# A change to a kernel

A Trainium2 kernel in raw Bass. Each change is traced through the code before it is run; then its result is given, and at the end why.

## The inputs

From the reference program:

~~~python
D_MODEL = 1024
BATCH = 1
SEQ = 256
DEPTH = 1
DEC_BATCH = 1
DEC_SEQ = 64
PAST_LEN = 512
CHUNK = 64
HEAD_DIM = 64
MIX_DIM = D_MODEL
ATT_DIM = MIX_DIM // 2
N_HEADS = ATT_DIM // HEAD_DIM
N_KV_HEADS = max(1, N_HEADS // 4)
Q_PER_KV = N_HEADS // N_KV_HEADS
KV_DIM = N_KV_HEADS * HEAD_DIM
CONV_DIM = MIX_DIM - ATT_DIM
CONV_W = 3
WINDOW = 128
WIN_CHUNKS = WINDOW // CHUNK
IN_DIM = ATT_DIM + 2 * KV_DIM + 3 * CONV_DIM
SPLITS = (ATT_DIM, ATT_DIM + KV_DIM, ATT_DIM + 2 * KV_DIM,
          ATT_DIM + 2 * KV_DIM + CONV_DIM, ATT_DIM + 2 * KV_DIM + 2 * CONV_DIM)
N_EXPERTS = 32
TOP_K = 4
D_FF = D_MODEL
SWIGLU_LIMIT = 7.0
SWIGLU_ALPHA = 1.702
ROW_BLOCK = 128
EPS = 1e-6
NEG = -1e30
kernel_name = 'hybrid_swa_sink_shortconv_moe_stream_step'
_drawn_inputs = setup_inputs
def setup_inputs(seed: int = 0) -> dict:
    key = jax.random.key(seed)
    ks = jax.random.split(key, 19)
    win_cache = min(WINDOW, PAST_LEN)
    def nrm(k, shape, scale=1.0):
        return jax.random.normal(k, shape, jnp.float32) * scale
    return {
        'x_prompt': nrm(ks[0], (BATCH, SEQ, D_MODEL)),
        'x_sample': nrm(ks[1], (DEC_BATCH, DEC_SEQ, D_MODEL)),
        'cache_k': nrm(ks[2], (DEPTH, DEC_BATCH, win_cache, N_KV_HEADS, HEAD_DIM)),
        'cache_v': nrm(ks[3], (DEPTH, DEC_BATCH, win_cache, N_KV_HEADS, HEAD_DIM)),
        'state_conv': nrm(ks[4], (DEPTH, DEC_BATCH, CONV_W - 1, CONV_DIM)),
        'norm1_g': 1.0 + nrm(ks[5], (DEPTH, D_MODEL), 0.1),
        'w_in': nrm(ks[6], (DEPTH, D_MODEL, IN_DIM), D_MODEL ** -0.5),
        'q_norm_g': 1.0 + nrm(ks[7], (DEPTH, HEAD_DIM), 0.1),
        'k_norm_g': 1.0 + nrm(ks[8], (DEPTH, HEAD_DIM), 0.1),
        'sinks': nrm(ks[9], (DEPTH, N_HEADS), 1.0),
        'conv_w': nrm(ks[10], (DEPTH, CONV_W, CONV_DIM), CONV_W ** -0.5),
        'w_out': nrm(ks[11], (DEPTH, MIX_DIM, D_MODEL), MIX_DIM ** -0.5),
        'norm2_g': 1.0 + nrm(ks[12], (DEPTH, D_MODEL), 0.1),
        'w_router': nrm(ks[13], (DEPTH, D_MODEL, N_EXPERTS), D_MODEL ** -0.5),
        'b_router': nrm(ks[14], (DEPTH, N_EXPERTS), 0.01),
        'w_gu': nrm(ks[15], (DEPTH, N_EXPERTS, D_MODEL, 2 * D_FF), D_MODEL ** -0.5),
        'b_gu': nrm(ks[16], (DEPTH, N_EXPERTS, 2 * D_FF), 0.01),
        'w_down': nrm(ks[17], (DEPTH, N_EXPERTS, D_FF, D_MODEL), D_FF ** -0.5),
        'b_down': nrm(ks[18], (DEPTH, N_EXPERTS, D_MODEL), 0.01),
    }
def setup_inputs(seed=0):
    import zlib
    import numpy as np
    out = dict(_drawn_inputs(seed))
    spreads = {}
    factors = {'q_norm_g': 2.719, 'sinks': 8.0, 'b_gu': 8.0, 'b_down': 8.0}
    for name, (base, spread) in spreads.items():
        noise = np.random.default_rng([zlib.crc32(name.encode()), seed]).standard_normal(out[name].shape)
        drawn = base * np.exp(spread * noise) if base else spread * noise
        out[name] = __import__('jax').numpy.asarray(drawn.astype(out[name].dtype))
    for name, factor in factors.items():
        out[name] = (out[name] * factor).astype(out[name].dtype)
    return out
~~~

## The kernel

This version passes the check below. Parts that the changes do not touch are left out, as marked.

~~~python
import itertools
from contextlib import ExitStack
import concourse.bass as bass
from concourse import mybir
ALU = mybir.AluOpType
ACT = mybir.ActivationFunctionType
AX = mybir.AxisListType
F32 = mybir.dt.float32
F32R = mybir.dt.float32r
I32 = mybir.dt.int32
P = 128
CHUNK = 64
HEAD_DIM = 64
TOP_K = 4
# ... lines 15 to 17 left out
CAP = 64
NO_LOGIT = 3.0e38
def hybrid_layer_kernel(nc, x_prompt, x_sample, cache_k, cache_v, state_conv, norm1_g, w_in, q_norm_g,
# ... lines 21 to 23 left out
    SEQ, D = x_prompt.shape[1:]
    DEC = x_sample.shape[1]
# ... lines 26 to 32 left out
    WIN = cache_k.shape[2]
    NE = w_router.shape[2]
    FF = w_down.shape[2]
    KT = D // P
    FT = FF // P
    CT = CONV // P
    TOK = SEQ + DEC
    NT = 3
    TT = [(0, P), (P, P), (2 * P, DEC)]
    HALF = D // 2
# ... lines 43 to 47 left out
    PAIRS = NE // 2
    ROUNDS = -(-TOK // CAP)
    FLAT = 2 * FF
    GUC, DNC = KT, FT * D // FLAT
    CH = GUC + DNC
    FPC = FLAT // D
    RING = 17
# ... lines 55 to 58 left out
    with ctx:
        def sb(name, shape, dt=F32):
            return ctx.enter_context(nc.sbuf_tensor(name, shape, dt))
# ... lines 62 to 75 left out
        def sem(name):
            return ctx.enter_context(nc.semaphore(name))
        ps = ctx.enter_context(nc.psum_tensor("ps", [P, 8, 512], F32))
# ... lines 79 to 97 left out
        xT = [work_region.put(f"xT{b}", KT, 2 * CAP) for b in range(2)]
# ... lines 99 to 128 left out
        ident = sb("ident", [P, P])
        ones = sb("ones", [P, P])
        before = sb("before", [P, P])
# ... lines 132 to 139 left out
        b_rt = sb("b_rt", [P, NE])
        g2 = sb("g2", [P, KT])
        b_guT = sb("b_guT", [P, 2 * FT, NE])
        x = sb("x", [P, NT, D])
        hn = sb("hn", [P, NT, D])
        ckT = sb("ckT", [P, P])
        qk_room = qk_sq[:, :, :].rearrange("p a t -> p (a t)")
        probs = qk_room[:, 0:4 * 256].rearrange("p (b k) -> p b k", b=4)
        cv = qk_room[:, 4 * 256:4 * 256 + UW - (CW - 1)]
        u_out = probsT[0:CW - 1, :, :]
        smx = sb("smx", [P, 8, 4])
# ... lines 151 to 157 stand in the diff
        gates = sb("gates", [P, NT, NE])
        gsum = sb("gsum", [P, NT])
        rank = sb("rank", [P, NT, NE])
        counts = sb("counts", [P, NE], I32)
        most = sb("most", [P, 1])
        most_i = sb("most_i", [P, 1], I32)
        gate_row = sb("gate_row", [P, 1])
        x_in = [sem(f"x_in{t}") for t in range(2)]
        wqkv_in, wch_in, wb_in, wo_in = sem("wqkv_in"), sem("wch_in"), sem("wb_in"), sem("wo_in")
        first_marked = sem("first_marked")
        b_down_in, sink_in, router_in = sem("b_down_in"), sem("sink_in"), sem("router_in")
        vec_in, bias_in, ck_in, cv_in = (sem(n) for n in ("vec_in", "bias_in", "ck_in", "cv_in"))
        chunk_in = [sem(f"chunk_in{q}") for q in range(RING)]
        chunk_used = sem("chunk_used")
        kv_stored = sem("kv_stored")
        y_stored = sem("y_stored")
        zeroed, consts, eps_set, heads_set = sem("zeroed"), sem("consts"), sem("eps_set"), sem("heads_set")
        router_set, conv_pad = sem("router_set"), sem("conv_pad")
        x_sumsq, x_std, x_rstd, x_scaled = (sem(n) for n in ("x_sumsq", "x_std", "x_rstd", "x_scaled"))
        vec_turned, vec_ready = sem("vec_turned"), sem("vec_ready")
        bias_turned, bias_ready = sem("bias_turned"), sem("bias_ready")
        x_turned, xnT_ready = sem("x_turned"), sem("xnT_ready")
        qk_done, qk_squared, head_ss, head_std, head_rstd, qk_ready = (sem(n) for n in (
            "qk_done", "qk_squared", "head_ss", "head_std", "head_rstd", "qk_ready"))
        v_done, v_ready = sem("v_done"), sem("v_ready")
        u_kept, conv_stored, wo_used = sem("u_kept"), sem("conv_stored"), sem("wo_used")
        bch_done, c_copied, u_ready, cv_step, conv_mixed = (sem(n) for n in (
            "bch_done", "c_copied", "u_ready", "cv_step", "conv_mixed"))
        sink_set, scores_done, smx_step, smx_neg, exp_done, probs_ready = (sem(n) for n in (
            "sink_set", "scores_done", "smx_step", "smx_neg", "exp_done", "probs_ready"))
        probs_turned, probsT_ready, att_done, att_mixed = (sem(n) for n in (
            "probs_turned", "probsT_ready", "att_done", "att_mixed"))
        k_turned, k_out_ready, u_turned, u_out_ready = (sem(n) for n in (
            "k_turned", "k_out_ready", "u_turned", "u_out_ready"))
        out_done, h_ready, h_sumsq, h_std, h_rstd, hn_ready = (sem(n) for n in (
            "out_done", "h_ready", "h_sumsq", "h_std", "h_rstd", "hn_ready"))
        h_turned, hT_ready, logits_done = sem("h_turned"), sem("hT_ready"), sem("logits_done")
        fold_set, parts_done, parts_copied = sem("fold_set"), sem("parts_done"), sem("parts_copied")
        router_scaled, counted = sem("router_scaled"), sem("counted")
        route, top_ready, gexp_done, sel_ready, ranked, rank_ready = (sem(n) for n in (
            "route", "top_ready", "gexp_done", "sel_ready", "ranked", "rank_ready"))
        counts_ready = sem("counts_ready")
        rows_moved, round_set = sem("rows_moved"), sem("round_set")
        gates_turned, gatesT_ready = sem("gates_turned"), sem("gatesT_ready")
# ... lines 202 to 207 stand in the diff
        g_copied, u_copied, gu_turned = sem("g_copied"), sem("u_copied"), sem("gu_turned")
        g_biased, g_ready, u_biased, u_clipped, sig_ready, gs_ready, he_ready = (sem(n) for n in (
            "g_biased", "g_ready", "u_biased", "u_clipped", "sig_ready", "gs_ready", "he_ready"))
        yh_ready, yl_ready = sem("yh_ready"), sem("yl_ready")
        scattered, last_but_one, added, y_ready = (sem(n) for n in ("scattered", "last_but_one", "added", "y_ready"))
# ... lines 213 to 233 left out
        def gu_banks(j):
            return ps[:, 0:4, :] if j == 0 else ps[:, 4:8, :]
        def by_feature(banks):
            return banks.rearrange("p a n -> p (a n)").rearrange("p (a f c) -> p a f c", a=2, c=2 * CAP)
        def gathered_banks(j):
            first = 4 if j < 2 else 2
            return ps[:, first:first + 2, :].rearrange("p a n -> p (a n)").rearrange("p (k c) -> p k c", c=2 * CAP)
        Y = ps[:, 2:4, :]
        OT = ps[:, 1, :]
        GT = ps[0:NE, 7, 0:NT * P]
# ... lines 244 to 250 stand in the diff
        for j in range(PAIRS + 1):
            for pair, chunks in ((j, range(GUC)), (j - 1, range(GUC, CH))):
# ... lines 253 to 272 stand in the diff
        def key_window(c):
            if c == SAMPLE:
                return 0, WIN + DEC
            first = max(0, c - WIN // CHUNK)
            return (first % 2) * CHUNK, (c + 1 - first) * CHUNK
        def features(part, f):
# ... lines 279 to 288 stand in the diff
            with eng.If(top > CAP):
                n_reg = eng.alloc_register("n_block_" + str(eng.engine).split(".")[-1])
                eng.reg_mov(n_reg, 1)
                if at_start:
                    at_start()
                with eng.Fori(1, ROUNDS) as q:
                    if each_round:
                        each_round(q)
                    with eng.Fori(0, NE) as e:
                        have = eng.value_load(counts[0:1, bass.ds(e, 1)], min_val=0, max_val=TOK)
                        with eng.If(have > q * CAP):
# ... lines 300 to 306 left out
        def _(sp):
# ... lines 308 to 311 left out
            sp.dma_start(x[:, 0:2, :], x_prompt.rearrange("b (t p) d -> p (b t) d", p=P)).then_inc(x_in[0], 16)
            sp.dma_start(x[0:DEC, 2, :], x_sample[0]).then_inc(x_in[1], 16)
            sp.dma_start(w_qkv[:, :, :], in_dram[:, :, 0:QKV]).then_inc(wqkv_in, 16)
            sp.wait_ge(bias_in, 16)
            sp.wait_ge(sink_in, 16)
            sp.dma_start(w_chc[:, :, :], in_dram[:, :, QKV + CONV:IN_DIM]).then_inc(wch_in, 16)
            sp.dma_start(w_b[:, :, :], in_dram[:, :, QKV:QKV + CONV]).then_inc(wb_in, 16)
# ... lines 319 to 324 left out
            for first, many in LOADS:
                for n in range(first, first + many):
                    if n == FREE_SLOTS:
                        sp.wait_ge(v_done, 1)
                    if n == QKV_SLOTS:
                        sp.wait_ge(bch_done, 3 * CT)
                    if BCH_SLOTS <= n < BCH_SLOTS + MIX // 2 - 1:
                        sp.wait_ge(wo_used, n - BCH_SLOTS + 1)
                    if n == BCH_SLOTS + MIX // 2 - 1:
                        sp.wait_ge(out_done, 2 * NT)
                        sp.wait_ge(u_kept, 2)
# ... lines 336 to 353 stand in the diff
                sp.dma_start(out_rows, x[:, 0:2, :]).then_inc(y_stored, 16)
                sp.dma_start(y_sample[0], x[0:DEC, 2, :]).then_inc(y_stored, 16)
                sp.wait_ge(y_stored, 16 * 6)
            def again(n, e):
                sp.wait_ge(chunk_used, n * CH + ALL - CH)
                for c in range(0, CH, 2):
                    load(e, c, 2, c)
            further_rounds(sp, again, at_end=store_again)
            sp.wait_ge(y_stored, 16 * 4)
            sp.wait_ge(kv_stored, 6 * 16)
            sp.wait_ge(conv_stored, 2 * 16)
        @block.gpsimd
        def _(pool):
            pool.memset(ident[:, :], 0.0).then_inc(zeroed, 1)
# ... lines 368 to 377 left out
            pool.memset(hn[DEC:P, NT - 1, :], 0.0).then_inc(hn_padded, 1)
            pool.memset(x[DEC:P, NT - 1, :], 0.0).then_inc(x_padded, 1)
# ... lines 380 to 382 left out
            pool.dma_start(rows_of(new_k_sample)[0:roll, :], ck_nat[DEC:WIN, :]).then_inc(kv_stored, 16)
            pool.wait_ge(cv_in, 16)
            pool.dma_start(rows_of(new_v_sample)[0:roll, :], cv_nat[DEC:WIN, :]).then_inc(kv_stored, 16)
# ... lines 386 to 389 left out
            pool.dma_start(b_rt[:, :], b_router.to_broadcast([P, NE])).then_inc(router_in, 16)
            pool.dma_start(rows_of(new_v_prompt), v_nat[:, 1, :]).then_inc(kv_stored, 16)
            pool.dma_start(rows_of(new_v_sample)[roll:WIN, :], v_nat[0:DEC, 2, :]).then_inc(kv_stored, 16)
            pool.wait_ge(k_out_ready, 2)
            pool.dma_start(rows_of(new_k_prompt), k_out[:, 0, :]).then_inc(kv_stored, 16)
            pool.dma_start(rows_of(new_k_sample)[roll:WIN, :], k_out[0:DEC, 1, :]).then_inc(kv_stored, 16)
# ... lines 396 to 401 left out
        def _(pe):
            mm = nc.tensor.matmul
# ... lines 404 to 559 left out
            def turn_h(t, out, tiles=range(KT)):
                _, n = TT[t]
# ... lines 562 to 564 left out
            def logit_parts(t):
                _, n = TT[t]
# ... lines 567 to 572 left out
            def logits(t):
                _, n = TT[t]
                pe.wait_ge(parts_copied, NTH_TILE.index(t) + 1)
                mm(LG[t][0:n, :], lg_parts[:, 0:n], fold[:, :], start=True, stop=True).then_inc(logits_done, 1)
            def ranks_first():
# ... lines 578 to 581 left out
                for t in (0, 2):
                    mm(RK_LAST[:, 0, :], ones[:, :], sel[:, t, :], start=(t == 0), stop=False, skip_group_check=True)
            def ranks_last():
                pe.wait_ge(sel_ready, NT)
                mm(RK_LAST[:, 0, :], before[:, :], sel[:, 1, :], start=False, stop=True, skip_group_check=True
                   ).then_inc(ranked, 1)
                for t in range(NT):
                    last = mm(COUNTS, ones[:, :], sel[:, t, :], start=(t == 0), stop=(t == NT - 1),
                              skip_group_check=True)
                last.then_inc(counted, 1)
            def gather(j, half, tiles=range(NT), experts=2, some=slice(None)):
# ... lines 593 to 599 stand in the diff
            pe.wait_ge(att_mixed, NCH)
            pe.wait_ge(conv_mixed, CT)
            project_out(0, 0)
            project_out(0, 1)
# ... lines 604 to 620 left out
            logits(2)
            pe.wait_ge(h_ready, 5)
            turn_h(1, TURNED_HALF[0], range(KT // 2))
            project_out(1, 1, range(MIX // 2, MIX - 1))
            ranks_first()
            project_out(1, 1, range(MIX - 1, MIX))
            pe.wait_ge(first_marked, 1)
            pe.wait_ge(hn_padded, 1)
            pe.wait_ge(hn_ready, 2)
# ... lines 630 to 645 stand in the diff
                for s in range(2):
                    for j in range(CT):
                        last = nc.tensor.transpose(ps[0:CW - 1, 6 + s, j * P:(j + 1) * P], u_last[:, s, j, :],
                                                   ident[:, :])
                last.then_inc(u_turned, 1)
            def turn_gates():
                pe.wait_ge(rank_ready, 1)
                for t in range(NT):
                    last = nc.tensor.transpose(GT[:, t * P:(t + 1) * P], gates[:, t, :], ident[:, :])
                last.then_inc(gates_turned, 1)
            def gate_up(j, k):
                first, second = NTH[(2 * j, k)], NTH[(2 * j + 1, k)]
# ... lines 658 to 665 left out
                even.then_inc(chunk_used, 1)
                odd.then_inc(chunk_used, 1)
            def down(j, m, hid=he, out=Y):
                first, second = NTH[(2 * j, GUC + m)], NTH[(2 * j + 1, GUC + m)]
# ... lines 670 to 679 left out
                even.then_inc(chunk_used, 1)
                odd.then_inc(chunk_used, 1)
            def turn_gu(told, banks):
                for part, copied in enumerate((g_copied, u_copied)):
                    pe.wait_ge(copied, told)
                    for f in range(FT):
                        last = nc.tensor.transpose(by_feature(banks)[:, part, f, :], gu_sb[:, features(part, f)],
                                                   ident[:, :])
                    last.then_inc(gu_turned, 1)
# ... lines 689 to 694 left out
            def scatter(j, u):
                t, half = u // 2, u % 2
                cols = slice(half * HALF, (half + 1) * HALF)
                for y in (y_hi, y_lo):
                    last = mm(ps[:, half, :], ohT[:, t * P:(t + 1) * P], y[:, cols],
                              start=(y is y_hi), stop=(y is y_lo and j != BIASED), skip_group_check=True)
                if j == BIASED:
                    last = mm(ps[:, half, :], gatesT[:, t * P:(t + 1) * P], b_dn[:, cols], start=False, stop=True,
                              skip_group_check=True)
                last.then_inc(scattered, 1)
            def keep_left():
                pe.wait_ge(added, 2 * NT * (PAIRS - 2))
                pe.wait_ge(u_biased, PAIRS)
                pe.wait_ge(x_padded, 1)
                for t in range(NT):
# ... lines 710 to 732 stand in the diff
                            pe.wait_ge(yl_ready, j - 1)
                            if j - 2 == BIASED:
                                pe.wait_ge(gatesT_ready, 1)
                                pe.wait_ge(b_down_in, 16)
                        else:
                            pe.wait_ge(added, 2 * NT * (j - 2) + k - 1)
                        scatter(j - 2, k - 1)
                        scatter(j - 2, k)
                    if k in (3, 5) and j + 1 < PAIRS:
# ... lines 742 to 745 left out
                        gather(j + 1, (k - 3) // 2).then_inc(gathered, 1)
# ... lines 747 to 749 left out
                if j + 1 < PAIRS:
                    pe.wait_ge(xT_front, j + 2)
                    pe.wait_ge(xT_back, j + 2)
                else:
                    pe.wait_ge(yl_ready, j - 1)
                for m in range(DNC):
# ... lines 756 to 758 left out
                    if m == 0:
                        turn_gu(j + 1, gu_banks(j))
                        if j == 1:
                            pe.wait_ge(u_biased, 1)
                        else:
                            pe.wait_ge(added, 2 * NT * (j - 1))
                        turn_oh(j)
            L = PAIRS - 1
# ... lines 767 to 778 stand in the diff
                    if a == FPC - 1:
                        pe.wait_ge(last_in, 32)
                    for half in range(2):
                        f = FT - FPC + a
                        cols = slice(a * D + half * HALF, a * D + (half + 1) * HALF)
                        even = mm(Y_LAST[0:CAP, half, :], he_last[:, f, 0:CAP], ring[:, first % RING, cols],
                                  start=False, stop=(f == FT - 1))
                        odd = mm(Y_LAST[CAP:P, half, :], he_last[:, f, CAP:P], ring[:, second % RING, cols],
                                 start=False, stop=(f == FT - 1))
                        if a == FPC - 1:
                            even.then_inc((front_down, chunk_used)[half], 1)
                            odd.then_inc((front_down, chunk_used)[half], 1)
            pe.wait_ge(he_ready, PAIRS)
            pe.wait_ge(u_biased, PAIRS)
            for m in range(DNC - 1):
                down(L, m, he_last, Y_LAST)
                if m == 0:
                    pe.wait_ge(ohT_ready, L)
                    turn_oh(PAIRS)
                else:
# ... lines 799 to 804 stand in the diff
            down_last()
            for half in range(2):
                pe.wait_ge((front_yh, yh_ready)[half], (1, PAIRS)[half])
# ... lines 808 to 814 stand in the diff
                for half in range(2):
                    gather(PAIRS, half, experts=1).then_inc(gathered, 1)
                turn_oh(n + PAIRS)
                pe.wait_ge(xT_front, n + PAIRS)
                pe.wait_ge(xT_back, n + PAIRS)
                GU = gu_banks(PAIRS)
                for k in range(GUC):
                    pe.wait_ge(chunk_in[k // 2 * 2], n * 16 + 16 * N_LANDED[k // 2 * 2])
                    for c in range(FLAT // 512):
                        last = mm(GU[0:CAP, c, :], xT[0][:, k, 0:CAP], ring[:, k, c * 512:(c + 1) * 512],
                                  start=(k == 0), stop=(k == KT - 1))
                    last.then_inc(chunk_used, 1)
                turn_gu(n + PAIRS, GU)
                pe.wait_ge(he_ready, n + PAIRS)
                for m in range(DNC):
                    pe.wait_ge(chunk_in[GUC + m // 2 * 2], n * 16 + 16 * N_LANDED[GUC + m // 2 * 2])
# ... lines 831 to 836 left out
                    last.then_inc(chunk_used, 1)
                pe.wait_ge(ohT_ready, n + PAIRS)
                pe.wait_ge(yl_ready, n + PAIRS)
                for u in range(2 * NT):
                    t, half = u // 2, u % 2
                    if u >= 2:
                        pe.wait_ge(added, n * 2 * NT + ADDED_LATE + u - 1)
# ... lines 844 to 846 left out
                    last.then_inc(scattered, 1)
            further_rounds(pe, again)
        @block.scalar
        def _(act):
            A = nc.scalar.activation
            rows = vec_rows
            act.dma_start(rows[V_G1:V_G1 + KT, :], norm1_g.rearrange("l (k p) -> (l k) p", p=P)).then_inc(vec_in, 16)
            act.dma_start(rows[V_CONV:V_CONV + CW * CT, :],
                           conv_w.rearrange("l w (c p) -> (l w c) p", p=P)).then_inc(vec_in, 16)
            for g in range(2):
                half = slice(g * HEAD_DIM, (g + 1) * HEAD_DIM)
                act.dma_start(rows[V_QG:V_QG + 1, half], q_norm_g).then_inc(vec_in, 16)
                act.dma_start(rows[V_KG:V_KG + 1, half], k_norm_g).then_inc(vec_in, 16)
            act.dma_start(rows[V_STATE:V_G2, :],
                           state_conv.rearrange("l b r (c p) -> (l b r c) p", p=P)).then_inc(vec_in, 16)
            act.dma_start(rows[V_G2:NV, :], norm2_g.rearrange("l (k p) -> (l k) p", p=P)).then_inc(vec_in, 16)
            act.dma_start(ck_nat[:, :], cache_k[0, 0].rearrange("t h d -> t (h d)")).then_inc(ck_in, 16)
            act.dma_start(cv_nat[:, :], cache_v[0, 0].rearrange("t h d -> t (h d)")).then_inc(cv_in, 16)
            act.dma_start(sink_row[:, :], sinks.to_broadcast([P, NH])).then_inc(sink_in, 16)
# ... lines 866 to 889 left out
            nc.scalar.copy(v_nat[:, 0:2, :].rearrange("p t n -> p (t n)"), ps[:, V_BANK, 0:2 * P]).then_inc(v_ready, 1)
            nc.scalar.copy(v_nat[0:DEC, 2, :], ps[0:DEC, V_BANK, 2 * P:3 * P]).then_inc(v_ready, 1)
            root_head(QT)
            def exps(c):
                off, n = key_window(c)
                act.wait_ge(smx_neg, 2 * (c + 1))
                for b in range(4):
                    A(probs[:, b, off:off + n], SC[:, b, off:off + n], ACT.Exp, bias=smx[:, 2, b:b + 1],
                      scale=HEAD_DIM ** -0.5, accum_out=smx[:, 4, b:b + 1]).then_inc(exp_done, 1)
                A(smx[:, 5, :], smx[:, 3, :], ACT.Exp).then_inc(exp_done, 1)
# ... lines 900 to 909 left out
            for n in range(3 * CT):
                if n % 3 == 0:
# ... lines 912 to 914 left out
                    nc.scalar.copy(c_sb[:, :], ps[:, BCH_BANK[0], 0:TOK]).then_inc(c_copied, 1)
# ... lines 916 to 920 left out
                elif n == 1:
                    act.wait_ge(k_turned, 1)
                    nc.scalar.copy(k_out[:, 0, :], KO[:, 0, :]).then_inc(k_out_ready, 1)
                    nc.scalar.copy(k_out[0:DEC, 1, :], KO[0:DEC, 1, :]).then_inc(k_out_ready, 1)
            act.wait_ge(u_ready, CT)
            for s, at in enumerate((SEQ, UW - (CW - 1))):
                nc.scalar.copy(u_last[:, s, :, :], uT[:, :, at:at + CW - 1]).then_inc(u_kept, 1)
            def square_h(t):
                _, n = TT[t]
# ... lines 930 to 933 left out
                A(junk_h[0:n, :], x[0:n, t, :], ACT.Square, accum_out=st[0:n, 0, t:t + 1]).then_inc(h_sumsq, 1)
            def root_h(t):
                _, n = TT[t]
                act.wait_ge(h_sumsq, NTH_TILE.index(t) + 1)
                A(st[0:n, 1, t:t + 1], st[0:n, 0, t:t + 1], ACT.Sqrt, bias=eps[0:n, :], scale=1.0 / D
                  ).then_inc(h_std, 1)
# ... lines 940 to 946 stand in the diff
                act.wait_ge(parts_done, 4 * (nth + 1))
                if nth:
                    act.wait_ge(logits_done, nth)
                nc.scalar.copy(lg_parts[:, 0:n], LG_PARTS[t][:, 0:n]).then_inc(parts_copied, 1)
            square_h(0)
            act.wait_ge(h_turned, 1)
            nc.scalar.copy(hT[:, :, :], TURNED).then_inc(hT_ready, 1)
# ... lines 954 to 959 left out
            nc.scalar.copy(hT_short[:, :, :], TURNED_SHORT).then_inc(hT_ready, 1)
# ... lines 961 to 963 left out
            nc.scalar.copy(hT[:, 0:KT // 2, :], TURNED_HALF[0]).then_inc(hT_ready, 1)
# ... lines 965 to 968 left out
            def exp_gates():
                act.wait_ge(top_ready, NT)
                for t, (_, n) in enumerate(TT):
                    A(gates[0:n, t, :], lg[0:n, t, :], ACT.Exp, bias=neg_top[0:n, t:t + 1]).then_inc(gexp_done, 1)
            def copy_g(banks):
                nc.scalar.copy(gu_sb[:, 0:FF], banks[:, 0:2, :].rearrange("p a n -> p (a n)")).then_inc(g_copied, 1)
            def sigmoid(told, j):
                act.wait_ge(g_ready, told)
                A(xT[j % 2][:, :, :], ge[:, :, :], ACT.Sigmoid, scale=ALPHA).then_inc(sig_ready, 1)
# ... lines 978 to 982 left out
            for j in range(PAIRS):
                if j == 0:
                    act.wait_ge(gates_turned, 1)
                    nc.scalar.copy(gatesT[:, :], GT).then_inc(gatesT_ready, 1)
                    act.wait_ge(u_turned, 1)
                    for s in range(2):
                        nc.scalar.copy(u_out[:, s, :], ps[0:CW - 1, 6 + s, :]).then_inc(u_out_ready, 1)
                if j >= 1:
                    sigmoid(j, j - 1)
                if j >= 2:
                    act.wait_ge(chunk_used, used_up_to(2 * j - 3, CH - 1))
                    act.wait_ge(scattered, 2 * NT * (j - 2))
                    scale_y(j - 1, Y)
                act.wait_ge(chunk_used, used_up_to(2 * j + 1, GUC - 1))
# ... lines 997 to 1000 left out
            act.wait_ge(chunk_used, used_up_to(NE - 3, CH - 1))
            act.wait_ge(scattered, 2 * NT * (PAIRS - 2))
# ... lines 1003 to 1006 left out
            A(y_hi[:, 0:HALF], Y_LAST[:, 0, :], ACT.Copy, scale=gate_row[:, 0:1]).then_inc(front_yh, 1)
            act.wait_ge(chunk_used, ALL)
            A(y_hi[:, HALF:D], Y_LAST[:, 1, :], ACT.Copy, scale=gate_row[:, 0:1]).then_inc(yh_ready, 1)
            for t, (_, n) in enumerate(TT):
                act.wait_ge(scattered, 2 * NT * (PAIRS - 2) + t + 1)
                nc.scalar.copy(x[0:n, t, 0:HALF], ps[0:n, LAST_BANK[2 * t], :]).then_inc(front_added, 1)
# ... lines 1013 to 1020 stand in the diff
                copy_g(gu_banks(PAIRS))
                sigmoid(n + PAIRS, PAIRS)
                act.wait_ge(chunk_used, n * CH + ALL)
# ... lines 1024 to 1026 left out
        def _(dve):
# ... lines 1028 to 1032 left out
            for g in range(2):
                half = slice(g * HEAD_DIM, (g + 1) * HEAD_DIM)
                V.memset(head_ones[half, half], 1.0).then_inc(heads_set, 1)
            for q in range(P // NE):
                part = slice(q * NE, (q + 1) * NE)
# ... lines 1038 to 1044 stand in the diff
                V.reciprocal(st[0:n, 2, t:t + 1], st[0:n, 1, t:t + 1]).then_inc(x_rstd, 1)
                dve.wait_ge(x_rstd, t + 1)
                V.tensor_scalar(hn[0:n, t, :], x[0:n, t, :], st[0:n, 2, t:t + 1], None, ALU.mult
                                ).then_inc(x_scaled, 1)
# ... lines 1049 to 1052 left out
            for t, (t0, n) in enumerate(TT):
# ... lines 1054 to 1062 left out
            for i in range(1 + QT):
# ... lines 1064 to 1066 left out
                if i == 0:
                    V.scalar_tensor_tensor(out=kT[:, :], in0=ps[:, QK_BANK[i], 0:TOK], scalar=vec[:, V_KG:V_KG + 1],
                                           in1=qk_sq[:, i, :], op0=ALU.mult, op1=ALU.mult).then_inc(qk_ready, 1)
# ... lines 1070 to 1084 left out
            def softmax(c):
# ... lines 1086 to 1092 left out
                V.scalar_tensor_tensor(out=smx[:, 1, :], in0=smx[:, 0, :], scalar=HEAD_DIM ** -0.5, in1=sink[:, :],
                                       op0=ALU.mult, op1=ALU.max).then_inc(smx_step, 1)
                dve.wait_ge(smx_step, S + 2)
                V.tensor_scalar(smx[:, 2, :], smx[:, 1, :], -1.0, None, ALU.mult).then_inc(smx_neg, 1)
# ... lines 1097 to 1104 left out
            def convolve(j):
# ... lines 1106 to 1120 left out
                V.tensor_scalar(cv[:, :], uT[:, j, 0:W], tap(0), None, ALU.mult).then_inc(cv_step, 1)
                dve.wait_ge(cv_step, 3 * j + 2)
                V.scalar_tensor_tensor(out=cv[:, :], in0=uT[:, j, 1:1 + W], scalar=tap(1), in1=cv[:, :],
                                       op0=ALU.mult, op1=ALU.add).then_inc(cv_step, 1)
                dve.wait_ge(cv_step, 3 * j + 3)
                V.scalar_tensor_tensor(out=cv[:, :], in0=uT[:, j, 2:2 + W], scalar=tap(2), in1=cv[:, :],
                                       op0=ALU.mult, op1=ALU.add).then_inc(rows_moved, 1)
# ... lines 1128 to 1146 left out
            def add_h(t, half):
                _, n = TT[t]
# ... lines 1149 to 1152 left out
            def invert_h(t):
                _, n = TT[t]
                dve.wait_ge(h_std, NTH_TILE.index(t) + 1)
                V.reciprocal(st[0:n, 2, t:t + 1], st[0:n, 1, t:t + 1]).then_inc(h_rstd, 1)
            n_route = [0]
            def then(ins):
                n_route[0] += 1
                ins.then_inc(route, 1)
                dve.wait_ge(route, n_route[0])
            def choose(t):
                _, n = TT[t]
                nth = NTH_TILE.index(t)
                dve.wait_ge(logits_done, nth + 1)
                dve.wait_ge(h_rstd, nth + 1)
# ... lines 1167 to 1174 stand in the diff
            def rank_tiles(tiles, src, told):
                dve.wait_ge(ranked, told)
                then(V.scalar_tensor_tensor(out=rank[:, tiles, :], in0=src, scalar=1.0, in1=sel[:, tiles, :],
                                            op0=ALU.add, op1=ALU.mult))
                n = len(range(NT)[tiles])
# ... lines 1180 to 1186 stand in the diff
            add_h(0, 0)
            add_h(0, 1)
            add_h(2, 0)
            add_h(2, 1)
# ... lines 1191 to 1195 left out
            rank_tiles(slice(0, NT, 2), RK[:, :, :], 1).then_inc(first_marked, 1)
            add_h(1, 1)
            dve.wait_ge(h_turned, 4)
            V.tensor_copy(hT[:, KT // 2:KT, :], TURNED_HALF[1]).then_inc(hT_ready, 1)
            invert_h(1)
            choose(1)
            rank_tiles(slice(1, 2), RK_LAST[:, :, :], 2).then_inc(oh_ready, 1)
# ... lines 1203 to 1221 left out
            def mark_gates(told, e, experts=2):
                V.tensor_tensor(
                    ohg[:, :, 0:experts, :],
                    row_ids[:, :].unsqueeze(1).unsqueeze(1).to_broadcast([P, NT, experts, CAP]),
                    rank[:, :, bass.ds(e, experts)].unsqueeze(3).to_broadcast([P, NT, experts, CAP]), ALU.is_equal
                    ).then_inc(ohg_step, 1)
                dve.wait_ge(ohg_step, told)
                V.tensor_tensor(ohg[:, :, 0:experts, :], ohg[:, :, 0:experts, :],
                                gates[:, :, bass.ds(e, experts)].unsqueeze(3).to_broadcast([P, NT, experts, CAP]),
                                ALU.mult).then_inc(ohg_ready, 1)
            def split_ohT(told, to):
# ... lines 1233 to 1245 stand in the diff
                each = 2 * CAP // experts
                def biased(part, to):
                    to_e = to[:, :, :].rearrange("p f (s c) -> p f s c", c=each)
                    bias = b_guT[:, part * FT:(part + 1) * FT, bass.ds(e, experts)].unsqueeze(3)
                    return V.tensor_tensor(to_e,
                                           by_feature(banks)[:, part, :, :].rearrange("p f (s c) -> p f s c", c=each),
                                           bias.to_broadcast([P, FT, experts, each]), ALU.add)
# ... lines 1253 to 1260 left out
            def hidden(told, j, to=he):
                sg = xT[j % 2]
                dve.wait_ge(sig_ready, told)
                V.tensor_tensor(sg[:, :, :], ge[:, :, :], sg[:, :, :], ALU.mult).then_inc(gs_ready, 1)
                dve.wait_ge(u_clipped, told)
                dve.wait_ge(gs_ready, told)
                V.scalar_tensor_tensor(out=to[:, :, :], in0=ue[:, :, :], scalar=1.0, in1=sg[:, :, :],
                                       op0=ALU.add, op1=ALU.mult).then_inc(he_ready, 1)
            def split_yl(told, rows):
                dve.wait_ge(yh_ready, told)
                V.scalar_tensor_tensor(out=y_lo[:, :], in0=rows.rearrange("p a n -> p (a n)"),
                                       scalar=gate_row[:, 0:1], in1=y_hi[:, :],
                                       op0=ALU.mult, op1=ALU.subtract).then_inc(yl_ready, 1)
            def add_rows(base, u, bank):
                t, half = u // 2, u % 2
                _, m = TT[t]
                cols = slice(half * HALF, (half + 1) * HALF)
# ... lines 1278 to 1284 stand in the diff
                    dve.wait_ge(gathered, 2 * (j + 1))
                    mark(2 * j + 2).then_inc(oh_ready, 1)
                if j == 0:
# ... lines 1288 to 1290 left out
                if j == 1:
                    gate_and_up(1, gu_banks(0), 0)
                if j >= 1:
                    if j >= 2:
                        dve.wait_ge(chunk_used, used_up_to(2 * j - 3, CH - 1))
                    hidden(j, j - 1)
                if j >= 2:
                    dve.wait_ge(gate_ready, j - 1)
                    dve.wait_ge(scattered, 2 * NT * (j - 2))
# ... lines 1300 to 1311 left out
                dve.wait_ge(chunk_used, used_up_to(2 * j + 1, GUC - 1))
# ... lines 1313 to 1315 left out
                if j >= 1:
                    gate_and_up(j + 1, gu_banks(j), 2 * j)
                    dve.wait_ge(scattered, 2 * NT * (j - 1))
# ... lines 1319 to 1326 left out
            dve.wait_ge(scattered, 2 * NT * (PAIRS - 2))
# ... lines 1328 to 1332 left out
            for half in range(2):
                dve.wait_ge((front_yh, yh_ready)[half], (1, PAIRS)[half])
                cols = slice(half * HALF, (half + 1) * HALF)
# ... lines 1336 to 1342 stand in the diff
            def next_round(q):
                V.tensor_scalar(row_ids[:, :], row_ids[:, :], float(CAP), None, ALU.add).then_inc(round_set, 1)
                dve.wait_ge(round_set, q)
                V.memset(smx[:, 0, 2:3], 0.0)
            def again(n, e):
                dve.wait_ge(added, n * 2 * NT + ADDED_LATE)
# ... lines 1349 to 1354 left out
                dve.wait_ge(chunk_used, n * CH + ALL - DNC)
# ... lines 1356 to 1362 left out
            further_rounds(dve, again, next_round, at_start=lambda: dve.wait_ge(y_stored, 16 * 4),
# ... lines 1364 to 1385 left out
~~~

## The check

Each version is built for the chip and then run in the instruction-level simulator with its race detector on. The run must end, and the outputs must be finite and agree with the reference within bounds. A version can fail by a data race, a semaphore race, a deadlock, NaN or inf, wrong values, a read of memory that it has not written, or a refusal by the build. The simulator fills memory that was never written with NaN and refuses most reads of bytes that still belong to an earlier tile.

## Change 1, to the kernel above

~~~diff
--- before.py
+++ after.py
@@ -151,7 +151,6 @@
         st = sb("st", [P, 4, NT])
         lg = sb("lg", [P, NT, NE])
         top8 = sb("top8", [P, NT, 8])
-        top4 = sb("top4", [P, NT, 8])
         left = sb("left", [P, NT, NE])
         sel = sb("sel", [P, NT, NE])
         neg_top = sb("neg_top", [P, NT])
@@ -202,6 +201,7 @@
         oh_ready, ohg_step, ohg_ready, oh_turned, gate_ready, ohT_ready = (sem(n) for n in (
             "oh_ready", "ohg_step", "ohg_ready", "oh_turned", "gate_ready", "ohT_ready"))
         gathered, xT_front, xT_back = sem("gathered"), sem("xT_front"), sem("xT_back")
+        first_gathered, xT_first = sem("first_gathered"), sem("xT_first")
         hn_padded, x_padded = sem("hn_padded"), sem("x_padded")
         last_in, front_down, front_yh, front_yl, front_added = (sem(n) for n in (
             "last_in", "front_down", "front_yh", "front_yl", "front_added"))
@@ -244,7 +244,7 @@
         Y_LAST = ps[:, 4:6, :]
         LAST_BANK = [0, 2, 6, 3, 7, 1]
         BIASED = 6
-        ADDED_LATE = 2 * NT * (PAIRS - 2) - NT
+        ADDED_LATE = 2 * NT * (PAIRS - 2) - 4
         gu_dram = w_gu.rearrange("l e (m p a) f -> (l e) m p (a f)", a=2, p=P)
         dn_dram = w_down.rearrange("l e (m p a) n -> (l e) m p (a n)", a=2 * FPC, p=P)
         IN_USE, ORDER = [], []
@@ -253,20 +253,21 @@
                 if 0 <= pair < PAIRS:
                     IN_USE += [(2 * pair + s, c) for c in chunks for s in range(2)]
                     ORDER += [(2 * pair + s, c + a) for c in chunks[::2] for s in range(2) for a in range(2)]
+        ALL, FINE = len(ORDER), 2 * GUC + 4
+        ORDER[ALL - FINE:] = IN_USE[ALL - FINE:]
         NTH = {ec: n for n, ec in enumerate(ORDER)}
-        ALL = len(ORDER)
         def used_up_to(e, c):
             return IN_USE.index((e, c)) + 1
         LOADS = []
-        for n in range(0, ALL - 4, 2):
+        for n in range(0, ALL - FINE, 2):
             LOADS += [(n, 2)] if n % RING < RING - 1 else [(n, 1), (n + 1, 1)]
-        LOADS += [(ALL - 4, 1), (ALL - 2, 1)]
+        LOADS += [(n, 1) for n in range(ALL - FINE, ALL - 2)]
         LANDED, N_LANDED = {}, [0] * RING
         for n, many in LOADS:
             N_LANDED[n % RING] += 1
             for a in range(many):
                 LANDED[n + a] = (chunk_in[n % RING], 16 * N_LANDED[n % RING])
-        for n in (ALL - 3, ALL - 1):
+        for n in (ALL - 2, ALL - 1):
             N_LANDED[n % RING] += 1
             LANDED[n] = (chunk_in[n % RING], 16 * N_LANDED[n % RING])
         in_dram = w_in.rearrange("l (k p) n -> p (l k) n", p=P)
@@ -279,10 +280,9 @@
             m, a = f // (2 * FPC), f % (2 * FPC)
             first = part * FF + m * 2 * FPC * P + a
             return slice(first, first + 2 * FPC * (P - 1) + 1, 2 * FPC)
-        def as_tiles(rows):
-            return rows.rearrange("r (m a p) -> r m p a", a=2, p=P)
-        def as_features(rows):
-            return rows.rearrange("r (m p a) -> r m p a", a=2, p=P)
+        def tile_features(k):
+            first = k // 2 * 2 * P + k % 2
+            return slice(first, first + 2 * P - 1, 2)
         def further_rounds(eng, step, each_round=None, at_start=None, at_end=None):
             eng.wait_ge(counts_ready, 2)
             top = eng.value_load(most_i[0:1, 0:1], min_val=0, max_val=TOK)
@@ -336,18 +336,17 @@
                 if first + many > RING:
                     sp.wait_ge(chunk_used, max(used_up_to(*ORDER[n - RING]) for n in range(max(RING, first), first + many)))
                 load(*ORDER[first], many, first % RING)
-            sp.wait_ge(chunk_used, max(used_up_to(*ORDER[n - RING]) for n in (ALL - 3, ALL - 1)))
+            sp.wait_ge(chunk_used, max(used_up_to(*ORDER[n - RING]) for n in (ALL - 2, ALL - 1)))
             for a in range(FPC):
-                for n in (ALL - 3, ALL - 1):
+                for n in (ALL - 2, ALL - 1):
                     e, c = ORDER[n]
                     first = (c - GUC) % 2 * FLAT + a * D
                     sp.dma_start(ring[:, n % RING, a * D:(a + 1) * D], dn_dram[e, (c - GUC) // 2][:, first:first + D]
                                  ).then_inc((chunk_in[n % RING], last_in)[a], 16)
             out_rows = y_prompt[0].rearrange("(t p) d -> p t d", p=P)
-            sp.wait_ge(added, ADDED_LATE + NT + 2)
-            sp.dma_start(out_rows[:, :, HALF:D], x[:, 0:2, HALF:D]).then_inc(y_stored, 16)
-            sp.wait_ge(added, ADDED_LATE + NT + 3)
-            sp.dma_start(y_sample[0][:, HALF:D], x[0:DEC, 2, HALF:D]).then_inc(y_stored, 16)
+            for t in range(2):
+                sp.wait_ge(added, 2 * NT * (PAIRS - 2) + t + 1)
+                sp.dma_start(out_rows[:, t, HALF:D], x[:, t, HALF:D]).then_inc(y_stored, 16)
             def store_again():
                 sp.wait_ge(y_ready, 1)
                 sp.wait_ge(y_stored, 16 * 4)
@@ -593,7 +592,7 @@
                 out = gathered_banks(j)
                 for k in range(half * KT // 2, (half + 1) * KT // 2)[some]:
                     for t in tiles:
-                        last = mm(out[:, k, 0:experts * CAP], hn[:, t, k * P:(k + 1) * P],
+                        last = mm(out[:, k, 0:experts * CAP], hn[:, t, tile_features(k)],
                                   oh[:, t, 0:experts, :].rearrange("p s c -> p (s c)"),
                                   start=(t == 0 and k % (KT // 2) == 0), stop=(t == tiles[-1]), skip_group_check=True)
                 return last
@@ -630,16 +629,17 @@
             gather(0, 0, (0, 2), some=slice(0, 2))
             pe.wait_ge(h_ready, 6)
             turn_h(1, TURNED_HALF[1], range(KT // 2, KT))
-            gather(0, 0, (0, 2), some=slice(2, 4))
+            gather(0, 0, (0, 2), some=slice(2, 3))
             pe.wait_ge(hT_ready, 4)
             logit_parts(1)
+            gather(0, 0, (0, 2), some=slice(3, 4))
+            logits(1)
             gather(0, 1, (0, 2), some=slice(0, 2))
-            logits(1)
-            gather(0, 1, (0, 2), some=slice(2, 4))
             ranks_last()
             pe.wait_ge(oh_ready, 1)
             pe.wait_ge(hn_ready, NT)
-            gather(0, 0, (1,)).then_inc(gathered, 1)
+            gather(0, 0, (1,), some=slice(0, 2)).then_inc(first_gathered, 1)
+            gather(0, 0, (1,), some=slice(2, 4)).then_inc(gathered, 1)
             def turn_u():
                 pe.wait_ge(u_kept, 2)
                 pe.wait_ge(gatesT_ready, 1)
@@ -710,23 +710,27 @@
                     mm(ps[:, LAST_BANK[2 * t], :], ident[:, :], x[:, t, 0:HALF], start=True, stop=False,
                        skip_group_check=True)
             for j in range(PAIRS):
-                pe.wait_ge(xT_front, j + 1)
+                pe.wait_ge(*((xT_front, j + 1) if j else (xT_first, 1)))
                 if j == 1:
                     pe.wait_ge(u_out_ready, 2)
                 if j >= 2:
                     pe.wait_ge(u_biased, j)
                 for k in range(GUC):
+                    if j == 0 and k == 2:
+                        pe.wait_ge(xT_front, 1)
                     if k == (KT // 2 if j == 0 else 0):
                         pe.wait_ge(xT_back, j + 1)
                     gate_up(j, k)
-                    if k == 3 and j == 0:
-                        turn_u()
-                    if k == 1:
-                        if j == 0:
+                    if j == 0:
+                        if k == 1:
+                            gather(0, 1, (0, 2), some=slice(2, 4))
                             gather(0, 1, (1,)).then_inc(gathered, 1)
+                        if k == 4:
                             turn_gates()
-                        if j == 1:
-                            turn_gu(1, gu_banks(0))
+                        if k == 6:
+                            turn_u()
+                    if j == 1 and k == 1:
+                        turn_gu(1, gu_banks(0))
                     if k in (1, 3, 5) and j >= 2:
                         if k == 1:
                             pe.wait_ge(ohT_ready, j - 1)
@@ -767,12 +771,13 @@
             def scatter_last(y, to, half, start, stop):
                 for t in range(NT):
                     last = mm(ps[:, LAST_BANK[2 * t + half], :], to[:, t * P:(t + 1) * P],
-                              y[:, half * HALF:(half + 1) * HALF], start=start, stop=stop, skip_group_check=True)
+                              y[:, half * HALF:(half + 1) * HALF], start=start and t < 2, stop=stop,
+                              skip_group_check=True)
                     if stop:
                         last.then_inc(scattered, 1)
                 return last
             def down_last():
-                first, second = ALL - 3, ALL - 1
+                first, second = ALL - 2, ALL - 1
                 for n in (first, second):
                     pe.wait_ge(*LANDED[n])
                 for a in range(FPC):
@@ -799,6 +804,9 @@
                     if m == 1:
                         pe.wait_ge(yl_ready, L)
                         pe.wait_ge(ohT_ready, PAIRS)
+                    if m == 2:
+                        mm(ps[:, LAST_BANK[5], :], ident[:, :], x[:, 2, HALF:D], start=True, stop=False,
+                           skip_group_check=True)
                     scatter_last(y_hi, ohT, m - 1, m == 2, False)
                     last = scatter_last(y_lo, ohT, m - 1, False, False)
             last.then_inc(last_but_one, 1)
@@ -808,7 +816,7 @@
                 scatter_last(y_hi, ohT_last, half, False, False)
                 pe.wait_ge((front_yl, yl_ready)[half], (1, PAIRS)[half])
                 scatter_last(y_lo, ohT_last, half, False, True)
-            pe.wait_ge(front_added, NT)
+            pe.wait_ge(front_added, NT + 1)
             def again(n, e):
                 pe.wait_ge(added, n * 2 * NT + ADDED_LATE)
                 pe.wait_ge(oh_ready, n + PAIRS)
@@ -940,7 +948,7 @@
             def scale_h(t):
                 _, n = TT[t]
                 act.wait_ge(h_rstd, NTH_TILE.index(t) + 1)
-                A(as_tiles(hn[0:n, t, :]), as_features(x[0:n, t, :]), ACT.Copy, scale=st[0:n, 2, t:t + 1]).then_inc(hn_ready, 1)
+                A(hn[0:n, t, :], x[0:n, t, :], ACT.Copy, scale=st[0:n, 2, t:t + 1]).then_inc(hn_ready, 1)
             def copy_parts(t):
                 _, n = TT[t]
                 nth = NTH_TILE.index(t)
@@ -1013,8 +1021,10 @@
             act.wait_ge(front_added, 2)
             act.dma_start(y_prompt[0].rearrange("(t p) d -> p t d", p=P)[:, :, 0:HALF], x[:, 0:2, 0:HALF]
                           ).then_inc(y_stored, 16)
-            act.wait_ge(front_added, 3)
-            act.dma_start(y_sample[0][:, 0:HALF], x[0:DEC, 2, 0:HALF]).then_inc(y_stored, 16)
+            act.wait_ge(scattered, 2 * NT * (PAIRS - 1))
+            nc.scalar.copy(x[0:DEC, 2, HALF:D], ps[0:DEC, LAST_BANK[5], :]).then_inc(front_added, 1)
+            act.wait_ge(front_added, 4)
+            act.dma_start(y_sample[0], x[0:DEC, 2, :]).then_inc(y_stored, 16)
             def again(n, e):
                 act.wait_ge(scattered, n * 2 * NT + 2 * NT * (PAIRS - 2))
                 act.wait_ge(chunk_used, n * CH + ALL - DNC)
@@ -1038,7 +1048,6 @@
                 V.tensor_copy(fold[part, :], ident[part, part]).then_inc(fold_set, 1)
             V.memset(gates[DEC:P, NT - 1, :], 0.0).then_inc(router_set, 1)
             V.memset(sel[DEC:P, NT - 1, :], 0.0).then_inc(router_set, 1)
-            V.memset(top4[:, :, :], NO_LOGIT).then_inc(router_set, 1)
             V.memset(uT[:, :, 0:CW - 1], 0.0).then_inc(conv_pad, 1)
             for t, (_, n) in enumerate(TT):
                 dve.wait_ge(x_std, t + 1)
@@ -1167,8 +1176,8 @@
                 then(V.scalar_tensor_tensor(out=lg[0:n, t, :], in0=LG[t][0:n, :], scalar=st[0:n, 2, t:t + 1],
                                             in1=b_rt[0:n, :], op0=ALU.mult, op1=ALU.add))
                 then(V.max(top8[0:n, t, :], lg[0:n, t, :]))
-                then(V.tensor_copy(top4[0:n, t, 0:TOP_K], top8[0:n, t, 0:TOP_K]))
-                then(V.match_replace(left[0:n, t, :], top4[0:n, t, :], lg[0:n, t, :], -NO_LOGIT))
+                then(V.memset(top8[0:n, t, TOP_K:], NO_LOGIT))
+                then(V.match_replace(left[0:n, t, :], top8[0:n, t, :], lg[0:n, t, :], -NO_LOGIT))
                 V.tensor_tensor(sel[0:n, t, :], left[0:n, t, :], lg[0:n, t, :], ALU.not_equal).then_inc(sel_ready, 1)
                 V.tensor_scalar(neg_top[0:n, t:t + 1], top8[0:n, t, 0:1], -1.0, None, ALU.mult).then_inc(top_ready, 1)
                 dve.wait_ge(sel_ready, nth + 1)
@@ -1180,7 +1189,7 @@
                 return V.tensor_tensor(oh[:, tiles, :, :],
                                        row_ids[:, :].unsqueeze(1).unsqueeze(1).to_broadcast([P, n, 2, CAP]),
                                        rank[:, tiles, 0:2].unsqueeze(3).to_broadcast([P, n, 2, CAP]), ALU.is_equal)
-            dve.wait_ge(router_set, 3)
+            dve.wait_ge(router_set, 2)
             dve.wait_ge(router_in, 48)
             V.tensor_tensor(w_rt[:, :, :], w_rt[:, :, :],
                             vec[:, V_G2:NV].unsqueeze(2).to_broadcast([P, KT, NE]), ALU.mult).then_inc(router_scaled, 1)
@@ -1233,13 +1242,13 @@
                 dve.wait_ge(oh_turned, told)
                 V.tensor_reduce(gate_row[:, :], OT[:, 0:NT * P], AX.X, ALU.add).then_inc(gate_ready, 1)
                 V.tensor_scalar(to[:, :], OT[:, 0:NT * P], 0.0, None, ALU.is_gt).then_inc(ohT_ready, 1)
+            def move_xT(j, tiles):
+                n = len(range(KT)[tiles])
+                return V.tensor_tensor(xT[j % 2][:, tiles, :], gathered_banks(j)[:, tiles, :],
+                                       g2[:, tiles].unsqueeze(2).to_broadcast([P, n, 2 * CAP]), ALU.mult)
             def copy_xT(told, j, half):
-                tiles = slice(half * KT // 2, (half + 1) * KT // 2)
-                gain = g2[:, tiles].unsqueeze(2)
                 dve.wait_ge(gathered, 2 * told - 1 + half)
-                V.tensor_tensor(xT[j % 2][:, tiles, :], gathered_banks(j)[:, tiles, :],
-                                gain.to_broadcast([P, KT // 2, 2 * CAP]), ALU.mult
-                                ).then_inc((xT_front, xT_back)[half], 1)
+                move_xT(j, slice(half * KT // 2, (half + 1) * KT // 2)).then_inc((xT_front, xT_back)[half], 1)
             def copy_u(banks):
                 V.tensor_copy(gu_sb[:, FF:FLAT], banks[:, 2:4, :].rearrange("p a n -> p (a n)")).then_inc(u_copied, 1)
             def gate_and_up(told, banks, e, experts=2):
@@ -1278,7 +1287,10 @@
                 dve.wait_ge(scattered, base + u + 1)
                 V.tensor_tensor(x[0:m, t, cols], ps[0:m, bank, :], x[0:m, t, cols], ALU.add).then_inc(added, 1)
             dve.wait_ge(kv_stored, 6 * 16)
-            copy_xT(1, 0, 0)
+            dve.wait_ge(first_gathered, 1)
+            move_xT(0, slice(0, 2)).then_inc(xT_first, 1)
+            dve.wait_ge(gathered, 1)
+            move_xT(0, slice(2, 4)).then_inc(xT_front, 1)
             copy_xT(1, 0, 1)
             for j in range(PAIRS):
                 if j + 1 < PAIRS:
@@ -1336,7 +1348,7 @@
                 V.scalar_tensor_tensor(out=y_lo[:, cols], in0=Y_LAST[:, half, :], scalar=gate_row[:, 0:1],
                                        in1=y_hi[:, cols], op0=ALU.mult, op1=ALU.subtract
                                        ).then_inc((front_yl, yl_ready)[half], 1)
-            for t, (_, n) in enumerate(TT):
+            for t, (_, n) in enumerate(TT[:2]):
                 dve.wait_ge(scattered, 2 * NT * (PAIRS - 2) + NT + t + 1)
                 V.tensor_tensor(x[0:n, t, HALF:D], ps[0:n, LAST_BANK[2 * t + 1], :], x[0:n, t, HALF:D], ALU.add
                                 ).then_inc(added, 1)
~~~

### Trace

1. The hunks, in order.
 - `top4` is dropped. `first_gathered` and `xT_first` are new semaphores. `ADDED_LATE` goes from -NT to -4.
 - The last FINE chunks of `ORDER` take use order and load singly; the split final loads become ALL-2 and ALL-1.
 - `as_tiles`/`as_features` give way to `tile_features`, used by `gather`.
 - SP stores the second halves of tiles 0 and 1 separately.
 - The PE's first gathers are reordered and split; `turn_gates` and `turn_u` move to k=4 and k=6.
 - `scatter_last` starts only for t<2; an identity matmul seeds `LAST_BANK[5]`.
 - `front_added` becomes NT+1. ACT copies and stores the sample's second half.
 - The DVE memsets `top8[..., 4:]`; `router_set` drops to 2; `move_xT` is split; the final adds cover two tiles.

2. Loads. KT=8, GUC=8, DNC=4, PAIRS=16, so ALL=16·24=384 and FINE=20. `ORDER` permutes groups of four, and 364 is a multiple of four, so replacing the tail by `IN_USE[364:]` repeats and loses nothing. `LOADS` pairs run to n=362, singles cover 364..381, and the split pair is 382 and 383. `ORDER[382]`=(30,11) and `ORDER[383]`=(31,11), so `down_last` takes the even expert first. Slots are 382%17=8 and 383%17=9. Could a load wait on a use that needs a later chunk? n=364 waits for `ORDER[347]`, n=381 for `ORDER[364]`; both are used well before the loaded chunk. `load`'s body is left out, but odd single chunks already occur where n%17=16. This closes.

3. `hn` layout. Formerly hn column (m,a,p) held feature 256m+2p+a. Now hn is in natural order and `tile_features(k)` gives `first = k // 2 * 2 * P + k % 2`, step 2, stop first+255: 128 elements. For k=7 that is 769..1023, stop 1024, in bounds. Tile k still holds the same features, so `g2` and the weight layout `(m p a)` still match. The stationary operand steps along the free dimension, a plain element step.

4. Router. `V.max` fills all 8 of `top8` under `then`; the memset overwrites columns 4..7 under `then`; `match_replace` reads four logits and four NO_LOGIT, just what `top4` held. `neg_top` reads column 0, intact. `router_set` now gets two increments (gates, sel), and the printed wait asks for 2. Any other waiter on it would be in lines left out.

5. The tail. Is the seed of `LAST_BANK[5]`=bank 1 safe after `OT` in that bank? `turn_oh(PAIRS)` fills bank 1 at m==0, the DVE reads it, and `pe.wait_ge(ohT_ready, PAIRS)` at m==1 comes before the seed at m==2. `x[:, 2, HALF:D]` is final after `pe.wait_ge(added, 2 * NT * (PAIRS - 2))` in `keep_left`, whose padding wait is `x_padded`. The keep_left call is in lines left out, but the half-0 scatter at m==1 has start False and needs it. The seed has start=True, and t=2 then accumulates.

6. Tail counts. `scattered` reaches 84+3+3=90, and ACT waits for 2·3·15=90 before copying bank 1 into x. `front_added` reaches 4; ACT and PE wait for 4. `added` ends at 84+2=86; a first further round waits 6+80=86. `y_stored` gets two stores from SP and two from ACT, 64 in all, as waited. The final add no longer touches tile 2, so ACT alone writes that half. These counts agree.

7. Turns at j=0. The ACT waits for `gates_turned` before copying `gatesT`, and `turn_u` waits for `gatesT_ready`; k=4 precedes k=6, so no cycle arises. The second gather half is finished at k==1, and `xT_back` is awaited at k=4, so the DVE's `gathered` wait for 2 is met in time.

8. Split first gather, has_written side. For j=0, `gathered_banks` is `ps[:, 4:6, :]` with 128 columns per k: k=0..3 occupy bank 4's 512 fp32, k=4..7 bank 5. The start falls at t=0, k=0 for bank 4 and at t=0, k=4 for bank 5, each first in its bank; the t=0 matmuls of the other k find the bits clear and overwrite. Values come out right in isolation.

9. Split first gather, bank side. The PE now issues `gather(0, 0, (1,), some=slice(0, 2)).then_inc(first_gathered, 1)` and directly afterwards `gather(0, 0, (1,), some=slice(2, 4)).then_inc(gathered, 1)`, with no wait between. The second call writes columns 256..511 of bank 4 on all 128 partitions. The DVE runs `dve.wait_ge(first_gathered, 1)` and then `move_xT(0, slice(0, 2))`, which reads columns 0..255 of bank 4 on the same partitions. Does anything order that read against the second call's matmuls? The DVE's `gathered` wait comes only after the first move, the PE waits for `xT_first` only after its gathers, and `kv_stored` concerns DMAs. Nothing printed does.

10. Does disjoint addressing excuse it? The Trainium skill's PSUM page says two engines on one bank and quadrant collide even at disjoint columns, without arbitration, and asks for guarding by bank × quadrant. Before the change `copy_xT(1, 0, 0)` waited for `gathered` 1, after the last write to bank 4. That wait now guards only the second move. A delay may put the read past the two matmuls in time, but a delay is not an ordering edge.

11. The move's destination. `gate_up(0, 0)` and `gate_up(0, 1)` read xT tiles 0 and 1, written before `xT_first`, while tiles 2 and 3 are written under `xT_front`, awaited at k==2. This part is disjoint and ordered.

12. Weighing. Loads, layout, router and tail counts hold. The remaining fault is the unordered DVE read of bank 4 against PE writes to bank 4, opened by `first_gathered`. A data race in the form of a bank conflict is forecast; the doubt is whether the check orders accesses by bank or by bytes.

Verdict before the run: it fails with a data race (chance of passing: 40 in 100).

### Result

The version failed with a data race.

~~~text
PsumBankConflict: PSUM bank conflict (core 0): DVE READ(ps) and the earlier PE WRITE(ps) both use PSUM bank 4, partitions 0-31, and nothing orders them: the earlier instruction is PE instruction #420 and engine DVE is only synchronized with PE instructions through #418.
Prior Instruction I-1167 :  PE Matmult out=[dt.float32@ps_set+2432:[[4096, 128], [1, 128]]] in=[dt.float32@oh_64_set+128:[[384, 128], [1, 128]], dt.float32@hn_set+1281:[[3072, 128], [2, 128]]] start_tensor_calc=False stop_tensor_calc=True tile_size=(128, 128) tile_position=(0, 0)  update:S[gathered]++1
Current Instruction I-5090 : DVE TensorTensor wait:S[first_gathered]>=1 out=[dt.float32@xT0_57_set:[[1024, 128], [1, 256]]] in=[dt.float32@ps_set+2048:[[4096, 128], [1, 256]], dt.float32@g2_set:[[8, 128], [1, 2], [0, 128]]] op=AluOpType.mult  update:S[xT_first]++1
~~~

## Trying a fix

Steps 9 and 10 found it: I-5090 reads bank 4 after `first_gathered`, synchronized through PE #418, while I-1167, PE #420, still writes there. The read needs `gathered` at 1. Waiting on the DVE, rather than holding the PE before the second gather, keeps the split moves and `xT_first`.

~~~diff
--- before.py
+++ after.py
@@ -202,5 +202,5 @@
             "oh_ready", "ohg_step", "ohg_ready", "oh_turned", "gate_ready", "ohT_ready"))
         gathered, xT_front, xT_back = sem("gathered"), sem("xT_front"), sem("xT_back")
-        first_gathered, xT_first = sem("first_gathered"), sem("xT_first")
+        xT_first = sem("xT_first")
         hn_padded, x_padded = sem("hn_padded"), sem("x_padded")
         last_in, front_down, front_yh, front_yl, front_added = (sem(n) for n in (
@@ -639,6 +639,5 @@
             pe.wait_ge(oh_ready, 1)
             pe.wait_ge(hn_ready, NT)
-            gather(0, 0, (1,), some=slice(0, 2)).then_inc(first_gathered, 1)
-            gather(0, 0, (1,), some=slice(2, 4)).then_inc(gathered, 1)
+            gather(0, 0, (1,)).then_inc(gathered, 1)
             def turn_u():
                 pe.wait_ge(u_kept, 2)
@@ -1288,7 +1287,6 @@
                 V.tensor_tensor(x[0:m, t, cols], ps[0:m, bank, :], x[0:m, t, cols], ALU.add).then_inc(added, 1)
             dve.wait_ge(kv_stored, 6 * 16)
-            dve.wait_ge(first_gathered, 1)
+            dve.wait_ge(gathered, 1)
             move_xT(0, slice(0, 2)).then_inc(xT_first, 1)
-            dve.wait_ge(gathered, 1)
             move_xT(0, slice(2, 4)).then_inc(xT_front, 1)
             copy_xT(1, 0, 1)
~~~

The last bank 4 matmul of pair 0 carries `gathered`, so both moves now follow every write there. The PE reaches that increment without needing `xT_first`, so no cycle forms. Its count stays 1, then 2 after the bank 5 gather, and `xT_first` still releases the first two `gate_up` calls. The risk is a second fault hidden behind this one, in the moved turns, the single loads or the tail, whose printed counts agree. Chance of passing: 82 in 100.

The patched version passed the check.

The run confirms that no unordered access to bank 4 is left for the check to find; the patched version was not run on a chip. The patch cures the fault by a real edge. It gives up `first_gathered` and the overlap of the first move with the second gather's writes. The cause's "rather than holding the PE" draws a false contrast: a PE wait for `xT_first` before that gather would also keep the split moves.

## Why change 1 failed

The deciding rule is in the message and on the Trainium skill's PSUM page: two engines on one bank × quadrant need ordering, even at disjoint columns. Before the change one `gathered` wait, raised by the last matmul into that bank, stood before the whole move.

By the skill page a chip is harmed too if the accesses overlap in time: `PSUM_COLLISION` and mostly wrong read data (not run).

The trace in hindsight. Steps 9 and 10 decided it, and both hold. The message settles step 12's doubt: the checker orders by bank, since columns 0..255 and 384..511 do not overlap. It also settles that no left-out DVE line supplied an order. Steps 4 and 5 rested partly on left-out lines, the other `router_set` waiters and the `keep_left` call; step 2 leaned on the unseen body of `load`. The patched version leaves those places untouched and passed in the simulator.

To carry over. When a producer's PSUM output is split so that a consumer may start on the first part, check whether the remaining writes share a bank and quadrant with that first read. If they do, the read must be ordered against those writes, before or after them, whatever columns each touches.
